# A change to a kernel

A Trainium2 kernel in Tile. Each change is traced through the code before it is run; then its result is given, and at the end why.

## The inputs

From the reference program:

~~~python
D_MODEL = 2048
BATCH = 1
SEQ = 2048
DEPTH = 1
D_MIX = D_MODEL
C_CONV = D_MIX // 2
HEAD_DIM = 64
N_HEADS = (D_MIX - C_CONV) // HEAD_DIM
N_KV = 2
GROUP = N_HEADS // N_KV
ATTN_W = N_HEADS * HEAD_DIM
KV_W = N_KV * HEAD_DIM
CONV_WIDTH = 31
WINDOW = 128
BLOCK = 128
LN_EPS = 1e-5
NEG_INF = -1e30
DEEPNORM_ALPHA = (2 * DEPTH) ** 0.25
DEEPNORM_BETA = (8 * DEPTH) ** -0.25
SPLIT_SIZES = (C_CONV, C_CONV, C_CONV, ATTN_W, KV_W, KV_W, ATTN_W)
D_IN = sum(SPLIT_SIZES)
SPLIT_POINTS = tuple(int(p) for p in np.cumsum(SPLIT_SIZES)[:-1])
kernel_name = "hybrid_conformer_conv_swa_sink_deepnorm"
_drawn_inputs = setup_inputs
def setup_inputs(seed: int = 0) -> dict:
    key = jax.random.key(seed)
    ks = jax.random.split(key, 12)
    f32 = jnp.float32
    x = jax.random.normal(ks[0], (BATCH, SEQ, D_MODEL), f32)
    w_in = jax.random.normal(ks[1], (DEPTH, D_MODEL, D_IN), f32) * D_MODEL ** -0.5
    b_in = jax.random.normal(ks[2], (DEPTH, D_IN), f32) * 0.02
    conv_w = jax.random.normal(ks[3], (DEPTH, CONV_WIDTH, C_CONV), f32) * CONV_WIDTH ** -0.5
    conv_b = jax.random.normal(ks[4], (DEPTH, C_CONV), f32) * 0.02
    conv_ln_g = 1.0 + 0.1 * jax.random.normal(ks[5], (DEPTH, C_CONV), f32)
    conv_ln_b = 0.02 * jax.random.normal(ks[6], (DEPTH, C_CONV), f32)
    sinks = 0.5 * jax.random.normal(ks[7], (DEPTH, N_HEADS), f32)
    w_out = (jax.random.normal(ks[8], (DEPTH, D_MIX, D_MODEL), f32)
             * D_MIX ** -0.5 * DEEPNORM_BETA)
    b_out = jax.random.normal(ks[9], (DEPTH, D_MODEL), f32) * 0.02
    ln_g = 1.0 + 0.1 * jax.random.normal(ks[10], (DEPTH, D_MODEL), f32)
    ln_b = 0.02 * jax.random.normal(ks[11], (DEPTH, D_MODEL), f32)
    return {"x": x, "w_in": w_in, "b_in": b_in, "conv_w": conv_w, "conv_b": conv_b,
            "conv_ln_g": conv_ln_g, "conv_ln_b": conv_ln_b, "sinks": sinks,
            "w_out": w_out, "b_out": b_out, "ln_g": ln_g, "ln_b": ln_b}
def setup_inputs(seed=0):
    import zlib
    import numpy as np
    out = dict(_drawn_inputs(seed))
    spreads = {}
    factors = {'b_in': 8.0,
     'conv_b': 8.0,
     'conv_ln_g': 3.658,
     'conv_ln_b': 8.0,
     'sinks': 8.0,
     'b_out': 3.325,
     'ln_b': 2.926}
    for name, (base, spread) in spreads.items():
        noise = np.random.default_rng([zlib.crc32(name.encode()), seed]).standard_normal(out[name].shape)
        drawn = base * np.exp(spread * noise) if base else spread * noise
        out[name] = __import__('jax').numpy.asarray(drawn.astype(out[name].dtype))
    for name, factor in factors.items():
        out[name] = (out[name] * factor).astype(out[name].dtype)
    return out
~~~

## The kernel

This version passes the check below.

~~~python
from collections import deque
import concourse.bass as bass
import concourse.tile as tile
from concourse import mybir
from concourse.masks import make_identity, make_lower_triangular, make_upper_triangular
from concourse._compat import with_exitstack
F32 = mybir.dt.float32
F32R = mybir.dt.float32r
I32 = mybir.dt.int32
U32 = mybir.dt.uint32
AF = mybir.ActivationFunctionType
ALU = mybir.AluOpType
AX = mybir.AxisListType
P = 128
S = 2048
D = 2048
CC = 1024
NH = 16
HD = 64
TAPS = 31
EPS = 1e-5
ALPHA = 2.0 ** 0.25
NEG = -1e30
SC = 512
NCH = S // SC
NB = SC // P
KT = D // P
NSLOT = 71
O_BIN, O_CW, O_CB, O_CG, O_CBE, O_SK = 0, 42, 42 + 248, 298, 306, 314
NCONST = 330
def col_tiles():
    order = [("k", 0), ("v", 0)]
    for r in range(4):
        order += [("cval", 2 * r), ("cglu", 2 * r), ("ag", 2 * r), ("ag", 2 * r + 1)]
        order += [("cval", 2 * r + 1), ("cglu", 2 * r + 1), ("q", 2 * r), ("q", 2 * r + 1)]
    order += [("cgate", j) for j in range(8)]
    return order
@with_exitstack
def hybrid_layer_kernel(ctx, tc, x, xT, w_in, w_out, consts, b_out, ln_g, ln_b, out):
    nc = tc.nc
    V, A, G, T = nc.vector, nc.scalar, nc.gpsimd, nc.tensor
    ORDER = col_tiles()
    const = ctx.enter_context(tc.tile_pool(name="const", bufs=1))
    slots = ctx.enter_context(tc.tile_pool(name="slots", bufs=NSLOT))
    wraw = ctx.enter_context(tc.tile_pool(name="wraw", bufs=3))
    wspl = ctx.enter_context(tc.tile_pool(name="wspl", bufs=3))
    hpool = ctx.enter_context(tc.tile_pool(name="hpool", bufs=3))
    small = ctx.enter_context(tc.tile_pool(name="small", bufs=4))
    ps_acc = ctx.enter_context(tc.tile_pool(name="ps_acc", bufs=4, space=bass.MemoryType.PSUM))
    ps_sc = ctx.enter_context(tc.tile_pool(name="ps_sc", bufs=1, space=bass.MemoryType.PSUM))
    ps_pt = ctx.enter_context(tc.tile_pool(name="ps_pt", bufs=1, space=bass.MemoryType.PSUM))
    ps_pv = ctx.enter_context(tc.tile_pool(name="ps_pv", bufs=1, space=bass.MemoryType.PSUM))
    def slot(name, dt=F32):
        return slots.tile([P, 512], dt, tag="slot", name=name)
    def acc_bank(name):
        return ps_acc.tile([P, 512], F32, tag="acc", name=name)
    cst = const.tile([P, NCONST], F32, name="cst")
    A.dma_start(out=cst, in_=consts)
    ident = const.tile([P, P], F32, name="ident")
    make_identity(nc, ident)
    m_le = const.tile([P, P], F32, name="m_le")
    make_upper_triangular(nc, m_le, val=1.0, diag=True)
    m_gt = const.tile([P, P], F32, name="m_gt")
    make_lower_triangular(nc, m_gt, val=1.0, diag=False)
    m_jgt = const.tile([P, P], F32, name="m_jgt")
    make_upper_triangular(nc, m_jgt, val=1.0, diag=False)
    ones = const.tile([P, P], F32, name="ones")
    G.memset(ones, 1.0 / CC)
    negc = const.tile([P, 1], F32, name="negc")
    G.memset(negc, NEG)
    half = const.tile([P, 42 + 16], F32, name="half")
    V.tensor_scalar(out=half[:, 0:42], in0=cst[:, O_BIN:O_BIN + 42], scalar1=0.5, scalar2=None, op0=ALU.mult)
    V.tensor_scalar(out=half[:, 42:58], in0=cst[:, O_CG:O_CG + 16], scalar1=0.5, scalar2=None, op0=ALU.mult)
    nsink = const.tile([P, 16], F32, name="nsink")
    V.tensor_scalar(out=nsink, in0=cst[:, O_SK:O_SK + 16], scalar1=-1.0, scalar2=None, op0=ALU.mult)
    carry = const.tile([P, 8, 30], F32, name="carry")
    G.memset(carry, 0.0)
    kh = const.tile([P, 5 * P], F32R, name="kh")
    kl = const.tile([P, 5 * P], F32R, name="kl")
    G.memset(kh[:, 4 * P:5 * P].bitcast(F32), 0.0)
    G.memset(kl[:, 4 * P:5 * P].bitcast(F32), 0.0)
    vt = const.tile([P, 5, 2, 192], F32R, name="vt")
    G.memset(vt.bitcast(F32), 0.0)
    def bc(t):
        return t.unsqueeze(1).broadcast_to([P, 4, P])
    def bin_col(t):
        return cst[:, O_BIN + t:O_BIN + t + 1]
    def copy(dst, src):
        A.activation(out=dst, in_=src, func=AF.Copy)
    def lo_part(eng, dst, src, hi):
        eng.tensor_tensor(out=dst, in0=src, in1=hi.bitcast(F32), op=ALU.subtract)
    def rsqrt_steps(v, y, tmp):
        st = [
            lambda: V.tensor_scalar(out=tmp.bitcast(I32), in0=v.bitcast(I32), scalar1=1, scalar2=None,
                                    op0=ALU.logical_shift_right),
            lambda: V.tensor_scalar(out=y.bitcast(I32), in0=tmp.bitcast(I32), scalar1=-1, scalar2=1597463007,
                                    op0=ALU.mult, op1=ALU.add),
        ]
        for _ in range(3):
            st += [
                lambda: V.tensor_tensor(out=tmp, in0=v, in1=y, op=ALU.mult),
                lambda: V.tensor_tensor(out=tmp, in0=tmp, in1=y, op=ALU.mult),
                lambda: V.tensor_scalar(out=tmp, in0=tmp, scalar1=-0.5, scalar2=1.5, op0=ALU.mult, op1=ALU.add),
                lambda: V.tensor_tensor(out=y, in0=y, in1=tmp, op=ALU.mult),
            ]
        return st
    def half_silu_parts(src, scale, bias, name):
        u, t = slot(name + "u"), slot(name + "t")
        A.activation(out=u, in_=src, func=AF.Identity, scale=scale, bias=bias)
        A.activation(out=t, in_=src, func=AF.Tanh, scale=scale, bias=bias)
        return u, t
    def silu_mul(dst, u, t):
        V.scalar_tensor_tensor(out=dst, in0=t, scalar=1.0, in1=u, op0=ALU.add, op1=ALU.mult)
    xs = {}
    ys = {}
    bg = deque()
    st = {}
    def run_bg(n):
        for _ in range(min(n, len(bg))):
            bg.popleft()()
    def load_x(c, i):
        t = wraw.tile([P, 1024], F32, tag="raw", name=f"xr{c}_{i}")
        nc.sync.dma_start(out=t, in_=xT[c, i])
        return t
    def split_x(c, i, t):
        for kk in range(2):
            hi, lo = slot(f"xh{c}_{i}_{kk}", F32R), slot(f"xl{c}_{i}_{kk}", F32R)
            src = t[:, kk * 512:(kk + 1) * 512]
            copy(hi, src)
            lo_part(V, lo, src, hi)
            xs[c, 2 * i + kk] = (hi, lo)
    def conv_steps(c, j, h):
        def wt(t):
            return cst[:, O_CW + j * TAPS + t:O_CW + j * TAPS + t + 1]
        r = {}
        def first():
            r[0] = acc_bank(f"cv0_{c}_{j}")
            V.tensor_scalar(out=r[0], in0=h[:, 0:SC], scalar1=wt(0), scalar2=cst[:, O_CB + j:O_CB + j + 1],
                            op0=ALU.mult, op1=ALU.add)
        def second():
            r[1] = acc_bank(f"cv1_{c}_{j}")
            V.tensor_scalar(out=r[1], in0=h[:, 1:1 + SC], scalar1=wt(1), scalar2=None, op0=ALU.mult)
        def tap(t):
            def f():
                a = r[t % 2]
                o = a
                if t == TAPS - 2:
                    o = r["tmp"] = slot(f"cvt_{c}_{j}")
                V.scalar_tensor_tensor(out=o, in0=h[:, t:t + SC], scalar=wt(t), in1=a, op0=ALU.mult, op1=ALU.add)
            return f
        def last():
            a = st["conv", j] = slot(f"conv{c}_{j}")
            V.tensor_tensor(out=a, in0=r["tmp"], in1=r[0], op=ALU.add)
            if j == 0:
                st["csum"] = a
            else:
                s = slot(f"csum{c}_{j}")
                G.tensor_tensor(out=s, in0=st["csum"], in1=a, op=ALU.add)
                st["csum"] = s
        return [first, second] + [tap(t) for t in range(2, TAPS)] + [last]
    def mean_bcast(src, name):
        ps = acc_bank(name)
        T.matmul(ps, ones, src, start=True, stop=True)
        return ps
    def conv_mean(c):
        ps = mean_bcast(st["csum"], f"mu{c}")
        mu = slot(f"mus{c}")
        copy(mu, ps)
        def sub(j):
            def f():
                a = st["conv", j]
                V.tensor_tensor(out=a, in0=a, in1=mu, op=ALU.subtract)
                q = slot(f"sq{c}_{j}")
                A.activation(out=q, in_=a, func=AF.Square)
                if j == 0:
                    st["vsum"] = q
                else:
                    s = slot(f"vsum{c}_{j}")
                    G.tensor_tensor(out=s, in0=st["vsum"], in1=q, op=ALU.add)
                    st["vsum"] = s
            return f
        bg.extend(sub(j) for j in range(8))
    def conv_var(c):
        ps = mean_bcast(st["vsum"], f"var{c}")
        v, y, tmp = slot(f"v{c}"), slot(f"rstd{c}"), slot(f"nt{c}")
        V.tensor_scalar(out=v, in0=ps, scalar1=EPS, scalar2=None, op0=ALU.add)
        bg.extend(rsqrt_steps(v, y, tmp))
        def fin(j):
            def f():
                a = st["conv", j]
                V.tensor_tensor(out=a, in0=a, in1=y, op=ALU.mult)
                u, t = half_silu_parts(a, half[:, 42 + j:43 + j], half[:, 50 + j:51 + j], f"cn{c}_{j}")
                silu_mul(u, u, t)
                bg_late.append((c, j, u))
                hi, lo = slot(f"ych{c}_{j}", F32R), slot(f"ycl{c}_{j}", F32R)
                V.tensor_tensor(out=u, in0=u, in1=st["gate", j], op=ALU.mult)
                copy(hi, u)
                lo_part(V, lo, u, hi)
                ys[c, 8 + j] = (hi, lo)
            return f
        bg_late = []
        bg.extend(fin(j) for j in range(8))
    def att_scores(c, r, b):
        sc = ps_sc.tile([P, 4, 256], F32, tag="sc", name=f"sc{c}_{r}_{b}")
        for kv in range(2):
            rows = slice(kv * HD, (kv + 1) * HD)
            for i in range(2):
                qh, ql = st["q", 2 * r + i]
                parts = [(qh, kh), (qh, kl), (ql, kh)]
                for n, (l, m) in enumerate(parts):
                    T.matmul(sc[:, kv * 2 + i, :], l[rows, b * P:(b + 1) * P], m[rows, b * P:b * P + 256],
                             start=(n == 0), stop=(n == 2))
        pr = slot(f"pr{c}_{r}_{b}")
        p3 = pr.rearrange("p (u j) -> p u j", u=4)
        copy(p3, sc[:, :, P:256])
        if c == 0 and b == 0:
            V.copy_predicated(out=p3, mask=bc(m_jgt).bitcast(U32), data=negc.unsqueeze(2).broadcast_to([P, 4, P]))
        else:
            V.copy_predicated(out=p3, mask=bc(m_jgt).bitcast(U32), data=sc[:, :, 0:P])
        sm = small.tile([P, 5, 4], F32, tag="sm", name=f"sm{c}_{r}_{b}")
        V.tensor_reduce(out=sm[:, 0, :], in_=p3, op=ALU.max, axis=AX.X)
        V.scalar_tensor_tensor(out=sm[:, 1, :], in0=sm[:, 0, :], scalar=-(HD ** -0.5), in1=nsink[:, 4 * r:4 * r + 4],
                               op0=ALU.mult, op1=ALU.min)
        V.tensor_tensor(out=sm[:, 2, :], in0=sm[:, 1, :], in1=cst[:, O_SK + 4 * r:O_SK + 4 * r + 4], op=ALU.add)
        for u in range(4):
            A.activation(out=p3[:, u, :], in_=p3[:, u, :], func=AF.Exp, scale=HD ** -0.5, bias=sm[:, 1, u:u + 1],
                         accum_out=sm[:, 3, u:u + 1])
        A.activation(out=sm[:, 4, :], in_=sm[:, 2, :], func=AF.Exp)
        V.tensor_tensor(out=sm[:, 3, :], in0=sm[:, 3, :], in1=sm[:, 4, :], op=ALU.add)
        V.reciprocal(out=sm[:, 0, :], in_=sm[:, 3, :])
        V.tensor_tensor(out=p3, in0=p3, in1=sm[:, 0, :].unsqueeze(2).broadcast_to([P, 4, P]), op=ALU.mult)
        st["p", r, b] = pr
    def att_transpose(c, r, b):
        pr = st.pop(("p", r, b))
        pt = ps_pt.tile([P, 4, P], F32, tag="pt", name=f"pt{c}_{r}_{b}")
        for u in range(4):
            T.transpose(out=pt[:, u, :], in_=pr[:, u * P:(u + 1) * P], identity=ident)
        res = []
        for n, m in (("c", m_le), ("u", m_gt)):
            if n == "u" and c == 0 and b == 0:
                continue
            raw = slot(f"pm{n}{c}_{r}_{b}")
            hi, lo = slot(f"ph{n}{c}_{r}_{b}", F32R), slot(f"pl{n}{c}_{r}_{b}", F32R)
            V.tensor_tensor(out=raw.rearrange("p (u j) -> p u j", u=4), in0=pt, in1=bc(m), op=ALU.mult)
            copy(hi, raw)
            lo_part(G, lo, raw, hi)
            res.append((hi, lo))
        st["pm", r, b] = res
    def att_values(c, r, b):
        res = st.pop(("pm", r, b))
        pv = ps_pv.tile([P, 256], F32, tag="pv", name=f"pv{c}_{r}_{b}")
        mm = []
        for n, (hi, lo) in enumerate(res):
            blk = b + 1 - n
            for kv in range(2):
                cols = slice(kv * 64, kv * 64 + P)
                mv = slice(kv * 256, kv * 256 + 256)
                mm += [(vt[:, blk, 0, cols], hi[:, mv]), (vt[:, blk, 0, cols], lo[:, mv]),
                       (vt[:, blk, 1, cols], hi[:, mv])]
        for n, (l, m) in enumerate(mm):
            T.matmul(pv, l, m, start=(n == 0), stop=(n == len(mm) - 1))
        cols = slice(b * P, (b + 1) * P)
        for i in range(2):
            e = 2 * r + i
            if b == 0:
                ys[c, e] = (slot(f"yah{c}_{e}", F32R), slot(f"yal{c}_{e}", F32R))
            hi, lo = ys[c, e]
            o = small.tile([P, P], F32, tag="o", name=f"o{c}_{e}_{b}")
            V.tensor_tensor(out=o, in0=pv[:, i * P:(i + 1) * P], in1=st["ag", e][:, cols], op=ALU.mult)
            copy(hi[:, cols], o)
            lo_part(V, lo[:, cols], o, hi[:, cols])
    def evac_in(c, t, kind, j, ps):
        b1, bh = bin_col(t), half[:, t:t + 1]
        if kind == "cval":
            u = st["u"] = slot(f"gu{c}_{j}")
            A.activation(out=u, in_=ps, func=AF.Identity, scale=0.5, bias=bh)
        elif kind == "cglu":
            g = slot(f"gt{c}_{j}")
            A.activation(out=g, in_=ps, func=AF.Tanh, scale=0.5, bias=bh)
            h = hpool.tile([P, SC + 30], F32, tag="h", name=f"h{c}_{j}")
            G.tensor_copy(out=h[:, 0:30], in_=carry[:, j, :])
            silu_mul(h[:, 30:30 + SC], st["u"], g)
            G.tensor_copy(out=carry[:, j, :], in_=h[:, SC:SC + 30])
            bg.extend(conv_steps(c, j, h))
        elif kind == "k":
            copy(kh[:, 0:P], kh[:, 4 * P:5 * P].bitcast(F32))
            copy(kl[:, 0:P], kl[:, 4 * P:5 * P].bitcast(F32))
            A.activation(out=kh[:, P:5 * P], in_=ps, func=AF.Identity, bias=b1)
            V.scalar_tensor_tensor(out=kl[:, P:5 * P], in0=ps, scalar=b1, in1=kh[:, P:5 * P].bitcast(F32),
                                   op0=ALU.add, op1=ALU.subtract)
        elif kind == "q":
            hi, lo = slot(f"qh{c}_{j}", F32R), slot(f"ql{c}_{j}", F32R)
            A.activation(out=hi, in_=ps, func=AF.Identity, bias=b1)
            V.scalar_tensor_tensor(out=lo, in0=ps, scalar=b1, in1=hi.bitcast(F32), op0=ALU.add, op1=ALU.subtract)
            st["q", j] = (hi, lo)
        elif kind == "v":
            raw = slot(f"vraw{c}")
            A.activation(out=raw, in_=ps, func=AF.Identity, bias=b1)
            copy(vt[:, 0], vt[:, 4].bitcast(F32))
            pt = ps_pt.tile([P, 4, P], F32, tag="pt", name=f"vT{c}")
            for b in range(NB):
                T.transpose(out=pt[:, b, :], in_=raw[:, b * P:(b + 1) * P], identity=ident)
            for kv in range(2):
                d = slice(kv * 128, kv * 128 + 64)
                src = pt[:, :, kv * 64:(kv + 1) * 64]
                copy(vt[:, 1:5, 0, d], src)
                V.tensor_tensor(out=vt[:, 1:5, 1, d], in0=src, in1=vt[:, 1:5, 0, d].bitcast(F32), op=ALU.subtract)
        else:
            u, g = half_silu_parts(ps, 0.5, bh, f"{kind}{c}_{j}")
            silu_mul(u, u, g)
            st["ag" if kind == "ag" else "gate", j] = u
    def bcast_row(src, d, name):
        t = slot(name)
        nc.sync.dma_start(out=t, in_=src[d * 512:(d + 1) * 512].partition_broadcast(P))
        return t
    def evac_out(c, d, s, ps):
        z = st["z", c, s, d] = slot(f"z{c}_{s}_{d}")
        V.scalar_tensor_tensor(out=z, in0=st["xn", s], scalar=ALPHA, in1=ps, op0=ALU.mult, op1=ALU.add)
        V.tensor_tensor(out=z, in0=z, in1=st["bo"], op=ALU.add)
        if d == 0:
            st["bn", c, s] = small.tile([P, 4, 6], F32, tag="bn", name=f"bn{c}_{s}", bufs=8)
        V.bn_stats(out=st["bn", c, s][:, d, :], in_=z)
    def out_norm(c):
        mv = small.tile([P, 4, 2], F32, tag="mv", name=f"mv{c}", bufs=2)
        w = small.tile([P, 4, 4], F32, tag="w", name=f"w{c}", bufs=2)
        steps = [lambda s=s: V.bn_aggr(out=mv[:, s, :], in_=st["bn", c, s]) for s in range(4)]
        steps.append(lambda: V.tensor_scalar(out=w[:, 0, :], in0=mv[:, :, 1], scalar1=EPS, scalar2=None, op0=ALU.add))
        steps += rsqrt_steps(w[:, 0, :], w[:, 1, :], w[:, 2, :])
        steps.append(lambda: V.scalar_tensor_tensor(out=w[:, 3, :], in0=mv[:, :, 0], scalar=-1.0, in1=w[:, 1, :],
                                                    op0=ALU.mult, op1=ALU.mult))
        def all_small():
            for f in steps:
                f()
            st["g", 0], st["b", 0] = bcast_row(ln_g, 0, f"g{c}_0"), bcast_row(ln_b, 0, f"b{c}_0")
        def fin(d, s):
            def f():
                if s == 0 and d < 3:
                    st["g", d + 1] = bcast_row(ln_g, d + 1, f"g{c}_{d + 1}")
                    st["b", d + 1] = bcast_row(ln_b, d + 1, f"b{c}_{d + 1}")
                z = st["z", c, s, d]
                A.activation(out=z, in_=z, func=AF.Identity, scale=w[:, 1, s:s + 1], bias=w[:, 3, s:s + 1])
                V.tensor_tensor(out=z, in0=z, in1=st["g", d], op=ALU.mult)
                G.tensor_tensor(out=z, in0=z, in1=st["b", d], op=ALU.add)
                r = c * SC + s * P
                G.dma_start(out=out[r:r + P, d * 512:(d + 1) * 512], in_=z)
            return f
        return [all_small] + [fin(d, s) for d in range(4) for s in range(4)]
    steps = []
    for c in range(NCH):
        for t, (kind, j) in enumerate(ORDER):
            for hf in range(2):
                steps.append(("in", c, t, kind, j, hf))
        for d in range(4):
            for p in range(8):
                steps.append(("out", c, d, p))
    raws, splits = {}, {}
    def load_w(n):
        if n >= len(steps):
            return
        s = steps[n]
        t = wraw.tile([P, 1024], F32, tag="raw", name=f"wr{n}")
        nc.sync.dma_start(out=t, in_=w_in[s[2], s[5]] if s[0] == "in" else w_out[s[2], s[3]])
        raws[n] = t
    def split_w(n):
        if n >= len(steps):
            return
        t = raws.pop(n)
        hi = wspl.tile([P, 1024], F32R, tag="wh", name=f"wh{n}")
        lo = wspl.tile([P, 1024], F32R, tag="wl", name=f"wl{n}")
        copy(hi, t)
        lo_part(G, lo, t, hi)
        splits[n] = (hi, lo)
    att = {}
    per = 84 + 32
    for c in range(NCH):
        base = c * per
        for r in range(4):
            t0 = base + 2 * (2 + 8 * (r + 1))
            for b in range(NB):
                gap = 4 if r < 3 else 3
                for k, f in enumerate((att_scores, att_transpose, att_values)):
                    att.setdefault(t0 + gap * b + 1 + 2 * k, []).append((f, c, r, b))
        att.setdefault(base + 76, []).append((conv_mean, c))
        att.setdefault(base + 80, []).append((conv_var, c))
    for i in range(8):
        split_x(0, i, load_x(0, i))
        if i == 5:
            load_w(0)
    split_w(0)
    load_w(1)
    split_w(1)
    load_w(2)
    xraw = {}
    ps = None
    for n, s in enumerate(steps):
        load_w(n + 3)
        split_w(n + 2)
        for f, *args in att.get(n, []):
            if f in (conv_mean, conv_var):
                run_bg(len(bg))
            f(*args)
        hi, lo = splits.pop(n)
        if s[0] == "in":
            _, c, t, kind, j, hf = s
            if hf == 0:
                ps = acc_bank(f"in{c}_{t}")
            for k in range(8):
                xh, xl = xs[c, hf * 8 + k]
                cols = slice(k * P, (k + 1) * P)
                T.matmul(ps, hi[:, cols], xh, start=(hf == 0 and k == 0), stop=False)
                T.matmul(ps, hi[:, cols], xl, start=False, stop=False)
                T.matmul(ps, lo[:, cols], xh, start=False, stop=(hf == 1 and k == 7))
            if hf == 1:
                evac_in(c, t, kind, j, ps)
            run_bg(5)
        else:
            _, c, d, p = s
            if d == 0 and p == 0:
                run_bg(len(bg))
            if p == 0:
                st["acc"] = [acc_bank(f"out{c}_{d}_{i}") for i in range(4)]
            if p == 2:
                st["bo"] = bcast_row(b_out, d, f"bo{c}_{d}")
            if 2 <= p < 6:
                xn = st["xn", p - 2] = slot(f"xn{c}_{d}_{p - 2}")
                r = c * SC + (p - 2) * P
                nc.sync.dma_start(out=xn, in_=x[r:r + P, d * 512:(d + 1) * 512])
            pi = d * 8 + p
            if c + 1 < NCH:
                if 22 <= pi < 30:
                    xraw[pi - 22] = load_x(c + 1, pi - 22)
                if pi >= 24:
                    split_x(c + 1, pi - 24, xraw.pop(pi - 24))
            for kk in range(2):
                k = 2 * p + kk
                yh, yl = ys[c, k]
                wh, wl = hi[:, kk * 512:(kk + 1) * 512], lo[:, kk * 512:(kk + 1) * 512]
                for i in range(4):
                    a = st["acc"][i]
                    cols = slice(i * P, (i + 1) * P)
                    T.matmul(a, yh[:, cols], wh, start=(k == 0), stop=False)
                    T.matmul(a, yh[:, cols], wl, start=False, stop=False)
                    T.matmul(a, yl[:, cols], wh, start=False, stop=(k == KT - 1))
            if p == 7:
                for i in range(4):
                    evac_out(c, d, i, st["acc"][i])
                if d == 3:
                    bg.extend(out_norm(c))
    run_bg(len(bg))
_ARRAYS = ["x", "xT", "w_in", "w_out", "consts", "b_out", "ln_g", "ln_b"]
def _layout(i):
    import numpy as np
    x = i["x"][0]
    xT = x.T.reshape(8, 2, P, NCH, SC).transpose(3, 0, 2, 1, 4).reshape(NCH, 8, P, 2 * SC)
    def head_pair(base, j):
        return list(range(base + 64 * j, base + 64 * j + 64)) + list(range(base + 64 * (j + 8), base + 64 * (j + 8) + 64))
    start = {"cval": 0, "cglu": 1024, "cgate": 2048, "k": 4096, "v": 4224}
    cols = []
    for kind, j in col_tiles():
        if kind in ("q", "ag"):
            cols += head_pair(3072 if kind == "q" else 4352, j)
        else:
            cols += list(range(start[kind] + P * j, start[kind] + P * (j + 1)))
    cols = np.array(cols)
    w_in = i["w_in"][0][:, cols].reshape(2, 8, P, 42, P).transpose(3, 0, 2, 1, 4).reshape(42, 2, P, 1024)
    rows = []
    for j in range(8):
        rows += head_pair(CC, j)
    rows = np.array(rows + list(range(CC)))
    w_out = i["w_out"][0][rows].reshape(8, 2, P, 4, 512).transpose(3, 0, 2, 1, 4).reshape(4, 8, P, 1024)
    sinks = i["sinks"][0]
    order = [2 * r + p + 8 * kv for r in range(4) for kv in range(2) for p in range(2)]
    def per_channel(a):
        return a.reshape(8, P).T
    consts = np.concatenate([
        i["b_in"][0][cols].reshape(42, P).T,
        i["conv_w"][0].T.reshape(8, P, TAPS).transpose(1, 0, 2).reshape(P, 8 * TAPS),
        per_channel(i["conv_b"][0]), per_channel(i["conv_ln_g"][0]), per_channel(i["conv_ln_b"][0]),
        np.broadcast_to(sinks[order], (P, NH))], axis=1)
    return {"x": x, "xT": xT, "w_in": w_in, "w_out": w_out, "consts": consts,
            "b_out": i["b_out"][0], "ln_g": i["ln_g"][0], "ln_b": i["ln_b"][0]}
def kernel(**inputs):
    import numpy as _np
    import concourse.bacc as _bacc
    import concourse.tile as _tile
    from concourse import mybir as _mybir
    from concourse.bass_utils import run_bass_kernel_spmd as _run
    data = _layout({k: _np.asarray(v) for k, v in inputs.items()})
    nc = _bacc.Bacc("TRN2", target_bir_lowering=False, num_devices=1)
    arrays, args = {}, []
    for name in _ARRAYS:
        a = _np.ascontiguousarray(data[name])
        arrays[f"in_{name}_dram"] = a
        args.append(nc.dram_tensor(f"in_{name}_dram", a.shape, _mybir.dt.from_np(a.dtype), kind="ExternalInput").ap())
    o = nc.dram_tensor("out_0_dram", (S, D), _mybir.dt.float32, kind="ExternalOutput").ap()
    with _tile.TileContext(nc) as tc:
        hybrid_layer_kernel(tc, *args, o)
    r = _run(nc, [arrays], core_ids=[0])
    return _np.asarray(r.results[0]["out_0_dram"]).reshape(1, S, D)
~~~

## The check

Each version is built for the chip and then run in the instruction-level simulator with its race detector on. The run must end, and the outputs must be finite and agree with the reference within bounds. A version can fail by a data race, a semaphore race, a deadlock, NaN or inf, wrong values, a read of memory that it has not written, or a refusal by the build. The simulator fills memory that was never written with NaN and refuses most reads of bytes that still belong to an earlier tile. Tile gives a tile its slot at its first write; tiles of one tag take their slots in the order in which the code first writes them, while other ready work may be reordered; a deadlock over slots is found when the kernel is built. The race detector takes semaphore waits and drains, with what follows from them, as order. Queue order serves between TensorE's matmuls and transposes, except in the row-tile case below; on another engine it does not order a compute instruction's write after an earlier compute instruction's read, whatever the distance. It also counts as data races, when nothing orders them, two engines on one PSUM bank and 32-partition quadrant, reads included; two matmuls from different row tiles of one tiling mode into one bank and quadrant; and two Pool instructions in which different Q7 cores both read or both write the same 16 partitions, the cores being counted from each operand's start partition. A wait on an engine's compute instruction covers its earlier compute instructions. Most reads of SBUF or PSUM bytes last written under another tensor's name are refused, padding included.

## Change 1, to the kernel above

~~~diff
--- before.py
+++ after.py
@@ -25,7 +25,7 @@
 NCH = S // SC
 NB = SC // P
 KT = D // P
-NSLOT = 71
+NSLOT = 69
 O_BIN, O_CW, O_CB, O_CG, O_CBE, O_SK = 0, 42, 42 + 248, 298, 306, 314
 NCONST = 330
 def col_tiles():
@@ -36,7 +36,7 @@
     order += [("cgate", j) for j in range(8)]
     return order
 @with_exitstack
-def hybrid_layer_kernel(ctx, tc, x, xT, w_in, w_out, consts, b_out, ln_g, ln_b, out):
+def hybrid_layer_kernel(ctx, tc, x, xT, w_first, w_in, w_out, consts, b_out, ln_g, ln_b, out):
     nc = tc.nc
     V, A, G, T = nc.vector, nc.scalar, nc.gpsimd, nc.tensor
     ORDER = col_tiles()
@@ -75,11 +75,11 @@
     V.tensor_scalar(out=nsink, in0=cst[:, O_SK:O_SK + 16], scalar1=-1.0, scalar2=None, op0=ALU.mult)
     carry = const.tile([P, 8, 30], F32, name="carry")
     G.memset(carry, 0.0)
-    kh = const.tile([P, 5 * P], F32R, name="kh")
+    ks = [const.tile([P, 5 * P], F32R, name=f"ks{kv}") for kv in range(2)]
     kl = const.tile([P, 5 * P], F32R, name="kl")
-    G.memset(kh[:, 4 * P:5 * P].bitcast(F32), 0.0)
-    G.memset(kl[:, 4 * P:5 * P].bitcast(F32), 0.0)
-    vt = const.tile([P, 5, 2, 192], F32R, name="vt")
+    for t in (*ks, kl):
+        G.memset(t[:, 4 * P:5 * P].bitcast(F32), 0.0)
+    vt = const.tile([P, 5, 3, P], F32R, name="vt")
     G.memset(vt.bitcast(F32), 0.0)
     def bc(t):
         return t.unsqueeze(1).broadcast_to([P, 4, P])
@@ -205,11 +205,10 @@
         for kv in range(2):
             rows = slice(kv * HD, (kv + 1) * HD)
             for i in range(2):
-                qh, ql = st["q", 2 * r + i]
-                parts = [(qh, kh), (qh, kl), (ql, kh)]
-                for n, (l, m) in enumerate(parts):
-                    T.matmul(sc[:, kv * 2 + i, :], l[rows, b * P:(b + 1) * P], m[rows, b * P:b * P + 256],
-                             start=(n == 0), stop=(n == 2))
+                qs = st["q", 2 * r + i][kv]
+                o = sc[:, kv * 2 + i, :]
+                T.matmul(o, qs[:, b * P:(b + 1) * P], ks[kv][:, b * P:b * P + 256], start=True, stop=False)
+                T.matmul(o, qs[rows, b * P:(b + 1) * P], kl[rows, b * P:b * P + 256], start=False, stop=True)
         pr = slot(f"pr{c}_{r}_{b}")
         p3 = pr.rearrange("p (u j) -> p u j", u=4)
         copy(p3, sc[:, :, P:256])
@@ -248,27 +247,32 @@
         st["pm", r, b] = res
     def att_values(c, r, b):
         res = st.pop(("pm", r, b))
-        pv = ps_pv.tile([P, 256], F32, tag="pv", name=f"pv{c}_{r}_{b}")
-        mm = []
-        for n, (hi, lo) in enumerate(res):
-            blk = b + 1 - n
-            for kv in range(2):
-                cols = slice(kv * 64, kv * 64 + P)
-                mv = slice(kv * 256, kv * 256 + 256)
-                mm += [(vt[:, blk, 0, cols], hi[:, mv]), (vt[:, blk, 0, cols], lo[:, mv]),
-                       (vt[:, blk, 1, cols], hi[:, mv])]
-        for n, (l, m) in enumerate(mm):
-            T.matmul(pv, l, m, start=(n == 0), stop=(n == len(mm) - 1))
+        pv = ps_pv.tile([P, 2, 256], F32, tag="pv", name=f"pv{c}_{r}_{b}")
+        for kv in range(2):
+            mv = slice(kv * 256, kv * 256 + 256)
+            mm = []
+            for n, (hi, lo) in enumerate(res):
+                v = vt[:, b + 1 - n]
+                mm.append((pv[:, kv, :], v[:, kv, :], hi[:, mv]))
+                mm.append((pv[0:HD, 0, :], v[:, 0, 0:HD], lo[:, mv]) if kv == 0 else
+                          (pv[:, 1, :], v[:, 2, :], lo[:, mv]))
+            for n, (o, l, m) in enumerate(mm):
+                T.matmul(o, l, m, start=(n == 0), stop=(n == len(mm) - 1))
+        o = small.tile([P, 2, P], F32, tag="o", name=f"o{c}_{r}_{b}")
+        of = o.rearrange("p i q -> p (i q)")
         cols = slice(b * P, (b + 1) * P)
+        for kv in range(2):
+            rows, other = slice(kv * HD, (kv + 1) * HD), slice((1 - kv) * HD, (2 - kv) * HD)
+            copy(of[rows], pv[other, kv, :])
+            V.tensor_tensor(out=of[rows], in0=of[rows], in1=pv[rows, kv, :], op=ALU.add)
         for i in range(2):
             e = 2 * r + i
             if b == 0:
                 ys[c, e] = (slot(f"yah{c}_{e}", F32R), slot(f"yal{c}_{e}", F32R))
             hi, lo = ys[c, e]
-            o = small.tile([P, P], F32, tag="o", name=f"o{c}_{e}_{b}")
-            V.tensor_tensor(out=o, in0=pv[:, i * P:(i + 1) * P], in1=st["ag", e][:, cols], op=ALU.mult)
-            copy(hi[:, cols], o)
-            lo_part(V, lo[:, cols], o, hi[:, cols])
+            V.tensor_tensor(out=o[:, i, :], in0=o[:, i, :], in1=st["ag", e][:, cols], op=ALU.mult)
+            copy(hi[:, cols], o[:, i, :])
+            lo_part(V, lo[:, cols], o[:, i, :], hi[:, cols])
     def evac_in(c, t, kind, j, ps):
         b1, bh = bin_col(t), half[:, t:t + 1]
         if kind == "cval":
@@ -283,16 +287,22 @@
             G.tensor_copy(out=carry[:, j, :], in_=h[:, SC:SC + 30])
             bg.extend(conv_steps(c, j, h))
         elif kind == "k":
-            copy(kh[:, 0:P], kh[:, 4 * P:5 * P].bitcast(F32))
-            copy(kl[:, 0:P], kl[:, 4 * P:5 * P].bitcast(F32))
-            A.activation(out=kh[:, P:5 * P], in_=ps, func=AF.Identity, bias=b1)
-            V.scalar_tensor_tensor(out=kl[:, P:5 * P], in0=ps, scalar=b1, in1=kh[:, P:5 * P].bitcast(F32),
-                                   op0=ALU.add, op1=ALU.subtract)
+            for t in (*ks, kl):
+                copy(t[:, 0:P], t[:, 4 * P:5 * P].bitcast(F32))
+            for kv in range(2):
+                rows = slice(kv * HD, (kv + 1) * HD)
+                for dst in (rows, slice((1 - kv) * HD, (2 - kv) * HD)):
+                    A.activation(out=ks[kv][dst, P:5 * P], in_=ps[rows], func=AF.Identity, bias=b1[rows])
+                V.scalar_tensor_tensor(out=kl[rows, P:5 * P], in0=ps[rows], scalar=b1[rows],
+                                       in1=ks[kv][rows, P:5 * P].bitcast(F32), op0=ALU.add, op1=ALU.subtract)
         elif kind == "q":
-            hi, lo = slot(f"qh{c}_{j}", F32R), slot(f"ql{c}_{j}", F32R)
-            A.activation(out=hi, in_=ps, func=AF.Identity, bias=b1)
-            V.scalar_tensor_tensor(out=lo, in0=ps, scalar=b1, in1=hi.bitcast(F32), op0=ALU.add, op1=ALU.subtract)
-            st["q", j] = (hi, lo)
+            st["q", j] = [slot(f"q{kv}_{c}_{j}", F32R) for kv in range(2)]
+            for kv in range(2):
+                qs = st["q", j][kv]
+                rows, other = slice(kv * HD, (kv + 1) * HD), slice((1 - kv) * HD, (2 - kv) * HD)
+                A.activation(out=qs[rows], in_=ps[rows], func=AF.Identity, bias=b1[rows])
+                V.scalar_tensor_tensor(out=qs[other], in0=ps[rows], scalar=b1[rows], in1=qs[rows].bitcast(F32),
+                                       op0=ALU.add, op1=ALU.subtract)
         elif kind == "v":
             raw = slot(f"vraw{c}")
             A.activation(out=raw, in_=ps, func=AF.Identity, bias=b1)
@@ -301,10 +311,12 @@
             for b in range(NB):
                 T.transpose(out=pt[:, b, :], in_=raw[:, b * P:(b + 1) * P], identity=ident)
             for kv in range(2):
-                d = slice(kv * 128, kv * 128 + 64)
-                src = pt[:, :, kv * 64:(kv + 1) * 64]
-                copy(vt[:, 1:5, 0, d], src)
-                V.tensor_tensor(out=vt[:, 1:5, 1, d], in0=src, in1=vt[:, 1:5, 0, d].bitcast(F32), op=ALU.subtract)
+                src = pt[:, :, kv * HD:(kv + 1) * HD]
+                hi, lo = vt[:, 1:5, kv, kv * HD:(kv + 1) * HD], vt[:, 1:5, kv, (1 - kv) * HD:(2 - kv) * HD]
+                copy(hi, src)
+                if kv == 1:
+                    copy(vt[:, 1:5, 2, HD:P], src)
+                V.tensor_tensor(out=lo, in0=src, in1=hi.bitcast(F32), op=ALU.subtract)
         else:
             u, g = half_silu_parts(ps, 0.5, bh, f"{kind}{c}_{j}")
             silu_mul(u, u, g)
@@ -315,41 +327,49 @@
         return t
     def evac_out(c, d, s, ps):
         z = st["z", c, s, d] = slot(f"z{c}_{s}_{d}")
-        V.scalar_tensor_tensor(out=z, in0=st["xn", s], scalar=ALPHA, in1=ps, op0=ALU.mult, op1=ALU.add)
-        V.tensor_tensor(out=z, in0=z, in1=st["bo"], op=ALU.add)
+        V.tensor_tensor(out=z, in0=ps, in1=st["xn", s], op=ALU.add)
         if d == 0:
             st["bn", c, s] = small.tile([P, 4, 6], F32, tag="bn", name=f"bn{c}_{s}", bufs=8)
         V.bn_stats(out=st["bn", c, s][:, d, :], in_=z)
+    def norm_small(c, ss):
+        n = len(ss)
+        mv = small.tile([P, 4, 2], F32, tag="mv", name=f"mv{c}_{ss[0]}")
+        w = small.tile([P, 4, 4], F32, tag="w", name=f"w{c}_{ss[0]}")
+        for k, s in enumerate(ss):
+            V.bn_aggr(out=mv[:, k, :], in_=st["bn", c, s])
+        V.tensor_scalar(out=w[:, 0, 0:n], in0=mv[:, 0:n, 1], scalar1=EPS, scalar2=None, op0=ALU.add)
+        for f in rsqrt_steps(w[:, 0, 0:n], w[:, 1, 0:n], w[:, 2, 0:n]):
+            f()
+        V.scalar_tensor_tensor(out=w[:, 3, 0:n], in0=mv[:, 0:n, 0], scalar=-1.0, in1=w[:, 1, 0:n],
+                               op0=ALU.mult, op1=ALU.mult)
+        for k, s in enumerate(ss):
+            st["nrm", s] = (w[:, 1, k:k + 1], w[:, 3, k:k + 1])
+    def load_gb(c, d):
+        st["g", d], st["b", d] = bcast_row(ln_g, d, f"g{c}_{d}"), bcast_row(ln_b, d, f"b{c}_{d}")
+    def norm_unit(c, s, d, eng, dma):
+        z = st["z", c, s, d]
+        rstd, nmr = st["nrm", s]
+        A.activation(out=z, in_=z, func=AF.Identity, scale=rstd, bias=nmr)
+        V.tensor_tensor(out=z, in0=z, in1=st["g", d], op=ALU.mult)
+        eng.tensor_tensor(out=z, in0=z, in1=st["b", d], op=ALU.add)
+        r = c * SC + s * P
+        dma.dma_start(out=out[r:r + P, d * 512:(d + 1) * 512], in_=z)
     def out_norm(c):
-        mv = small.tile([P, 4, 2], F32, tag="mv", name=f"mv{c}", bufs=2)
-        w = small.tile([P, 4, 4], F32, tag="w", name=f"w{c}", bufs=2)
-        steps = [lambda s=s: V.bn_aggr(out=mv[:, s, :], in_=st["bn", c, s]) for s in range(4)]
-        steps.append(lambda: V.tensor_scalar(out=w[:, 0, :], in0=mv[:, :, 1], scalar1=EPS, scalar2=None, op0=ALU.add))
-        steps += rsqrt_steps(w[:, 0, :], w[:, 1, :], w[:, 2, :])
-        steps.append(lambda: V.scalar_tensor_tensor(out=w[:, 3, :], in0=mv[:, :, 0], scalar=-1.0, in1=w[:, 1, :],
-                                                    op0=ALU.mult, op1=ALU.mult))
-        def all_small():
-            for f in steps:
-                f()
-            st["g", 0], st["b", 0] = bcast_row(ln_g, 0, f"g{c}_0"), bcast_row(ln_b, 0, f"b{c}_0")
+        def first():
+            norm_small(c, range(4))
+            load_gb(c, 0)
         def fin(d, s):
             def f():
                 if s == 0 and d < 3:
-                    st["g", d + 1] = bcast_row(ln_g, d + 1, f"g{c}_{d + 1}")
-                    st["b", d + 1] = bcast_row(ln_b, d + 1, f"b{c}_{d + 1}")
-                z = st["z", c, s, d]
-                A.activation(out=z, in_=z, func=AF.Identity, scale=w[:, 1, s:s + 1], bias=w[:, 3, s:s + 1])
-                V.tensor_tensor(out=z, in0=z, in1=st["g", d], op=ALU.mult)
-                G.tensor_tensor(out=z, in0=z, in1=st["b", d], op=ALU.add)
-                r = c * SC + s * P
-                G.dma_start(out=out[r:r + P, d * 512:(d + 1) * 512], in_=z)
+                    load_gb(c, d + 1)
+                norm_unit(c, s, d, G, G)
             return f
-        return [all_small] + [fin(d, s) for d in range(4) for s in range(4)]
+        return [first] + [fin(d, s) for d in range(4) for s in range(4)]
     steps = []
     for c in range(NCH):
-        for t, (kind, j) in enumerate(ORDER):
-            for hf in range(2):
-                steps.append(("in", c, t, kind, j, hf))
+        steps += [("first", c, p) for p in range(8)]
+        for t in range(4, len(ORDER)):
+            steps += [("in", c, t, *ORDER[t], hf) for hf in range(2)]
         for d in range(4):
             for p in range(8):
                 steps.append(("out", c, d, p))
@@ -359,7 +379,8 @@
             return
         s = steps[n]
         t = wraw.tile([P, 1024], F32, tag="raw", name=f"wr{n}")
-        nc.sync.dma_start(out=t, in_=w_in[s[2], s[5]] if s[0] == "in" else w_out[s[2], s[3]])
+        src = {"first": lambda: w_first[s[2]], "in": lambda: w_in[s[2] - 4, s[5]], "out": lambda: w_out[s[2], s[3]]}
+        nc.sync.dma_start(out=t, in_=src[s[0]]())
         raws[n] = t
     def split_w(n):
         if n >= len(steps):
@@ -382,34 +403,68 @@
                     att.setdefault(t0 + gap * b + 1 + 2 * k, []).append((f, c, r, b))
         att.setdefault(base + 76, []).append((conv_mean, c))
         att.setdefault(base + 80, []).append((conv_var, c))
-    for i in range(8):
-        split_x(0, i, load_x(0, i))
-        if i == 5:
-            load_w(0)
+    xraw = {}
+    ps = None
+    def mm3(o, lh, ll, mh, ml, start, stop):
+        T.matmul(o, lh, mh, start=start, stop=False)
+        T.matmul(o, lh, ml, start=False, stop=False)
+        T.matmul(o, ll, mh, start=False, stop=stop)
+    def out_mm(c, p, kk, i, hi, lo):
+        k = 2 * p + kk
+        yh, yl = ys[c, k]
+        w, cols = slice(kk * 512, (kk + 1) * 512), slice(i * P, (i + 1) * P)
+        mm3(st["acc"][i], yh[:, cols], yl[:, cols], hi[:, w], lo[:, w], k == 0, k == KT - 1)
+    xraw[0] = load_x(0, 0)
+    load_w(0)
+    xraw[1] = load_x(0, 1)
+    split_x(0, 0, xraw.pop(0))
     split_w(0)
     load_w(1)
-    split_w(1)
-    load_w(2)
-    xraw = {}
-    ps = None
     for n, s in enumerate(steps):
-        load_w(n + 3)
-        split_w(n + 2)
+        c = s[1]
+        if c == 0 and s[0] == "first":
+            i = s[2]
+            if i < 7:
+                split_x(0, i + 1, xraw.pop(i + 1))
+                split_w(n + 1)
+            if i < 6:
+                xraw[i + 2] = load_x(0, i + 2)
+            load_w(n + 2)
+            if i == 7:
+                load_w(n + 3)
+                split_w(n + 1)
+                split_w(n + 2)
+        else:
+            load_w(n + 3)
+            split_w(n + 2)
         for f, *args in att.get(n, []):
             if f in (conv_mean, conv_var):
                 run_bg(len(bg))
             f(*args)
-        hi, lo = splits.pop(n)
-        if s[0] == "in":
+        if s[0] == "first":
+            p = s[2]
+            hi, lo = splits.pop(n)
+            if p == 0:
+                st["acc"] = [acc_bank(f"in{c}_{t}") for t in range(4)]
+            for kk in range(2):
+                k = 2 * p + kk
+                xh, xl = xs[c, k]
+                for t in range(4):
+                    cols = slice((2 * t + kk) * P, (2 * t + kk + 1) * P)
+                    mm3(st["acc"][t], hi[:, cols], lo[:, cols], xh, xl, k == 0, k == KT - 1)
+            if p == 7:
+                for t in range(4):
+                    evac_in(c, t, *ORDER[t], st["acc"][t])
+            run_bg(3)
+        elif s[0] == "in":
             _, c, t, kind, j, hf = s
+            hi, lo = splits.pop(n)
             if hf == 0:
                 ps = acc_bank(f"in{c}_{t}")
             for k in range(8):
                 xh, xl = xs[c, hf * 8 + k]
                 cols = slice(k * P, (k + 1) * P)
-                T.matmul(ps, hi[:, cols], xh, start=(hf == 0 and k == 0), stop=False)
-                T.matmul(ps, hi[:, cols], xl, start=False, stop=False)
-                T.matmul(ps, lo[:, cols], xh, start=False, stop=(hf == 1 and k == 7))
+                mm3(ps, hi[:, cols], lo[:, cols], xh, xl, hf == 0 and k == 0, hf == 1 and k == 7)
             if hf == 1:
                 evac_in(c, t, kind, j, ps)
             run_bg(5)
@@ -425,29 +480,43 @@
                 xn = st["xn", p - 2] = slot(f"xn{c}_{d}_{p - 2}")
                 r = c * SC + (p - 2) * P
                 nc.sync.dma_start(out=xn, in_=x[r:r + P, d * 512:(d + 1) * 512])
+            if 4 <= p:
+                xn = st["xn", p - 4]
+                V.scalar_tensor_tensor(out=xn, in0=xn, scalar=ALPHA, in1=st["bo"], op0=ALU.mult, op1=ALU.add)
             pi = d * 8 + p
             if c + 1 < NCH:
                 if 22 <= pi < 30:
                     xraw[pi - 22] = load_x(c + 1, pi - 22)
                 if pi >= 24:
                     split_x(c + 1, pi - 24, xraw.pop(pi - 24))
-            for kk in range(2):
-                k = 2 * p + kk
-                yh, yl = ys[c, k]
-                wh, wl = hi[:, kk * 512:(kk + 1) * 512], lo[:, kk * 512:(kk + 1) * 512]
-                for i in range(4):
-                    a = st["acc"][i]
-                    cols = slice(i * P, (i + 1) * P)
-                    T.matmul(a, yh[:, cols], wh, start=(k == 0), stop=False)
-                    T.matmul(a, yh[:, cols], wl, start=False, stop=False)
-                    T.matmul(a, yl[:, cols], wh, start=False, stop=(k == KT - 1))
-            if p == 7:
-                for i in range(4):
-                    evac_out(c, d, i, st["acc"][i])
-                if d == 3:
-                    bg.extend(out_norm(c))
+            if c + 1 < NCH or d < 3:
+                hi, lo = splits.pop(n)
+                for kk in range(2):
+                    for i in range(4):
+                        out_mm(c, p, kk, i, hi, lo)
+                if p == 7:
+                    for i in range(4):
+                        evac_out(c, d, i, st["acc"][i])
+                    if d == 3:
+                        bg.extend(out_norm(c))
+            elif p < 5:
+                hi, lo = splits.pop(n)
+                for kk in range(2):
+                    for i in range(4):
+                        out_mm(c, p, kk, i, hi, lo)
+            elif p == 7:
+                for d2 in range(4):
+                    load_gb(c, d2)
+                for i, q in [(0, 5), (0, 6), (1, 5), (1, 6), (0, 7), (1, 7), (2, 5), (2, 6), (2, 7), (3, 5), (3, 6), (3, 7)]:
+                    for kk in range(2):
+                        out_mm(c, q, kk, i, *splits[n - 7 + q])
+                    if q == 7:
+                        evac_out(c, d, i, st["acc"][i])
+                        norm_small(c, [i])
+                        for d2 in range(4):
+                            norm_unit(c, i, d2, G if d2 % 2 == 0 else V, nc.sync)
     run_bg(len(bg))
-_ARRAYS = ["x", "xT", "w_in", "w_out", "consts", "b_out", "ln_g", "ln_b"]
+_ARRAYS = ["x", "xT", "w_first", "w_in", "w_out", "consts", "b_out", "ln_g", "ln_b"]
 def _layout(i):
     import numpy as np
     x = i["x"][0]
@@ -462,7 +531,9 @@
         else:
             cols += list(range(start[kind] + P * j, start[kind] + P * (j + 1)))
     cols = np.array(cols)
-    w_in = i["w_in"][0][:, cols].reshape(2, 8, P, 42, P).transpose(3, 0, 2, 1, 4).reshape(42, 2, P, 1024)
+    w = i["w_in"][0][:, cols]
+    w_first = w[:, :4 * P].reshape(8, 2, P, 4, P).transpose(0, 2, 3, 1, 4).reshape(8, P, 1024)
+    w_in = w[:, 4 * P:].reshape(2, 8, P, 38, P).transpose(3, 0, 2, 1, 4).reshape(38, 2, P, 1024)
     rows = []
     for j in range(8):
         rows += head_pair(CC, j)
@@ -477,7 +548,7 @@
         i["conv_w"][0].T.reshape(8, P, TAPS).transpose(1, 0, 2).reshape(P, 8 * TAPS),
         per_channel(i["conv_b"][0]), per_channel(i["conv_ln_g"][0]), per_channel(i["conv_ln_b"][0]),
         np.broadcast_to(sinks[order], (P, NH))], axis=1)
-    return {"x": x, "xT": xT, "w_in": w_in, "w_out": w_out, "consts": consts,
+    return {"x": x, "xT": xT, "w_first": w_first, "w_in": w_in, "w_out": w_out, "consts": consts,
             "b_out": i["b_out"][0], "ln_g": i["ln_g"][0], "ln_b": i["ln_b"][0]}
 def kernel(**inputs):
     import numpy as _np
~~~

### Trace

1. The hunks in order.
- `NSLOT` goes from 71 to 69 (tag `slot`, 2 KiB each).
- New DRAM input `w_first`.
- `kh` becomes `ks[0]`, `ks[1]`; `vt` becomes `[P, 5, 3, P]`.
- `att_scores`: two matmuls per unit into `sc` (2 banks) instead of three.
- `att_values`: `pv` fills its bank as `[P, 2, 256]`, and `o` doubles.
- `evac_in`: for k and q half-partition writes, some moved by 64 partitions; for v, column halves of the new `vt`.
- `evac_out`: ALPHA and bias move onto `xn`. The norm is split into `norm_small`, `load_gb`, `norm_unit`.
- Steps: 8 `first` steps with four `acc` banks replace tiles 0 to 3; `wraw` and `wspl` start-up is rewritten.
- Output loop: last chunk, d=3 holds p=5..7 and finishes per row block.
- `_layout`: `w_first`, and `w_in` with 38 tiles.

2. SBUF bytes per partition before. Constants: 1320 + 5·512 + 4 + 232 + 64 + 960 + 5120 + 7680 = 17940. Slots 145408, `wraw` 12288, `wspl` 24576, `h` 6504, small 320+2048+768+64+128 = 3328. Total 210044. Changes: slots −4096, third k tile +2560, `vt` 7680 again, `o` +2048, `mv` and `w` with 4 buffers +192. New total 210748, against about 212992 usable (the Trainium skill's SBUF size table: 224 less 16 KiB). It fits with about 1,900 bytes left. PSUM stays 4+2+1+1 = 8 banks.

3. Step numbering. A chunk has 8 + 38·2 = 84 input steps, and tile t≥4 starts at 8+2(t−4) = 2t, as before. `per = 84 + 32` and every `att` key still hold. The last attention key is 68+9+5 = 82.

4. Do 69 slots suffice? Near the end of the input phase, at step 77 `att_transpose` for r=3, b=2 comes first. Live: xs 32, attention ys 16, conv 8, mu 1, vsum 1 (subs 0 to 4 ran at 76), gates 4 (69, 71, 73, 75), ag 2: 64. The four q tiles are last read by the b=3 score matmuls. Those write only `sc`, free once `pr` of b=2 is copied, so they need no new slot and may go ahead. The transpose then needs hi, lo of "c" and raw, hi, lo of "u": 64+5 = 69. It fits exactly.

5. Neighbouring points. Step 75, `pr` b=2 with q held: 32+16+8+3+csum 1+ag 2+q 4+1 = 67. Step 77, sub 5: 64 + gate 1 + sq + sum = 67, once the b=2 values (no slots needed) have run. Step 80, transpose b=3: 32+16+8+1+6+2 = 65, plus 5 = 70. Is that a cycle? The xs tiles are last read by tile 41's matmuls, which need `acc` banks, not slots. `var`, `in40`, `in41` hold three of four banks with `in39` evacuated at 79, so they can finish and release xs. The constant 71 had the same shape at step 81 (73 in code order). No cycle found.

6. Other phases. Output d=3: ys 32−4p plus xs 4(p+1) is 36, z 12, xn 4, bo 1: 53. The `first` steps of c≥1: xs 32, z 16, up to 4 g/b: 52; `run_bg(3)` drains 17 closures within 6 steps. Last chunk p=7: ys 12, z 12, xn 4, g/b 8, bo 1: 37.

7. `acc` banks. At p=0 of `first`, the four output banks were evacuated at the previous p=7, and `bg` holds only `out_norm`, which takes none. At step 7 four evacuations precede `run_bg(3)`, where cv0 and cv1 take two banks; in4 is the third live. This closes.

8. Start-up pools. `wraw` (3): x0, w0, x1, then w1 after x0 is split. Step i splits x(i+1), w(n+1), then loads x(i+2), w(n+2). At i=7: loads 9 and 10 while w8 is held, three raws; splits 8 and 9 join 7, three in `wspl`. Step 8 loads 11 and splits 10. Every index is loaded once before its split. For the tail, p=5 makes split p7 beside p5 and p6: three, p4 being done. `splits[n - 7 + q]` names p5..p7.

9. Layout. `w_first` is (p, P, t, kk, P), so column (2t+kk)·128 matches `cols`. `w_in[s[2] - 4, s[5]]` is tile minus 4 and half. `xs[c, 2p+kk]` matches the 8×2 split of rows.

10. Scores. `ks[kv]` holds hi k of head kv in both halves; `qs` has hi in `rows`, lo in `other`. The first matmul gives qh·kh + ql·kh, the second qh·kl over 64 rows. All three terms are present. Both parts of `ks` columns P:5P are written, 0:P is copied from 4P:5P, memset first. Each group finishes before the next start in its bank, so cleared bits do no harm.

11. Is there a row-tile race in `sc`? A 128-row matmul and a 64-row one at row 64 share bank 1. The check names different row tiles of one tiling mode; these are of two modes. The two 64-row tiles go to different banks (kv=0 to bank 0, kv=1 to bank 1). By the check's words queue order serves, though this mix is new and carries the main doubt.

12. Values. For kv=0, `v[:, 0, :]` is [hi|lo]: rows 0:64 get hi·ph, 64:128 lo·ph; the second matmul adds hi·pl on 0:64. For kv=1 the halves swap, and `vt[..., 2, 0:64]` is zero from the memset, so adding to all rows is right. kv=1's start clears bits only after kv=0's group is complete. Partitions 64:128 of kv=0 end without a stop, but `last_mm` has no effect. Then `of[rows] = pv[other] + pv[rows]`, the right sum.

13. Operands. The ScalarE copy shifts by 64 partitions, a quadrant-aligned start. The VectorE add has one PSUM and one SBUF input. In q, in1 and scalar both start at `rows`; only the output differs. ScalarE and VectorE both read `pv` and `ps`, and Tile serializes same-bank pairs.

14. Output. xn s is loaded at p=s+2, scaled at p=s+4 with `bo` from p=2, and read after p=7: ALPHA·x + b + ps, as before. `norm_small(c, [i])` uses width-1 slices and four `w` buffers for four blocks. `t` is reused in the k branch after `b1` is taken.

15. Weighing. No step yields a certain fault. The tightest places are the exact 69 at step 77, closed by the score matmuls needing no slot, and the mixed row modes in `sc`, closed by the words "of one tiling mode". The riskiest new access is `T.matmul(o, qs[rows, ...], kl[rows, ...])` after the full-height matmul. The forecast is a pass, with a slot deadlock as the next likeliest.

Verdict before the run: it passes the check (chance of passing: 80 in 100).

### Result

The version deadlocked.

~~~text
DeadlockException: Deadlock detected!
Tile h1_3_7001 (needed by I-7002, InstTensorCopy from kernel.py::285) is waiting for a slot of tag 'h' of pool 'hpool' (bufs=3); all of that tag's slots are held by h1_0_5934, h1_1_6232, h1_2_6575.
Tile plu0_3_1_3778 (needed by I-3781, InstTensorTensor from kernel.py::91) is waiting for a slot of tag 'slot' of pool 'slots' (bufs=69); all of that tag's slots are held by ag0_6u_2924, ag0_7u_3017, cgate0_0u_3562, cgate0_1u_3644, cgate0_2u_3754, conv0_0_721, conv0_1_1045, conv0_2_1461, conv0_3_1885, conv0_4_2301, conv0_5_2725, conv0_6_3141, conv0_7_3568, phc0_3_1_3771, phu0_3_1_3777, plc0_3_1_3772, pmu0_3_1_3776, q0_0_6_3346, q0_0_7_3440, q1_0_6_3347, q1_0_7_3441, xh0_0_0_130, xh0_0_1_134, xh0_1_0_144, xh0_1_1_148, xh0_2_0_188, xh0_2_1_192, xh0_3_0_228, xh0_3_1_232, xh0_4_0_268, xh0_4_1_272, [cut]
Tile sc0_3_3_4017 (needed by I-4018, InstMatmult from kernel.py::210) is waiting for a slot of tag 'sc' of pool 'ps_sc' (bufs=1); all of that tag's slots are held by sc0_3_2_3813.
Tile wh83_4182 (needed by I-4184, InstActivation from kernel.py::89) is waiting for a slot of tag 'wh' of pool 'wspl' (bufs=3); all of that tag's slots are held by wh80_4013, wh81_4068, wh82_4123.
Tile wr86_4286 (needed by I-4287, InstDMACopy from kernel.py::383) is waiting for a slot of tag 'raw' of pool 'wraw' (bufs=3); all of that tag's slots are held by wr83_4121, wr84_4180, wr85_4220.
If the tiles on a line above must be live at the same time, raise bufs= for their tag or give some of them another tag.
  line 567, in kernel: with _tile.TileContext(nc) as tc:
~~~

## Trying a fix

The slot line says `plu0_3_1`, the fifth tile of `att_transpose` for r=3, b=1 (step 74), finds all 69 slots held. Recounted, with the cut part likely the remaining `xs` and `ys`: `xs` 32, attention `ys` 16, `conv` 8, gates 3, `q` 4, `ag` 2, then `phc`, `plc`, `pmu`, `phu`; plu would be the 70th. `csum0_7` is absent, likely released by an early mean matmul. The b=1 values need plu; the `pr` of b=2 queues behind it, so `sc0_3_2` stays held, `sc0_3_3` waits and the `q` tiles stay. `NSLOT = 69` set this off. A repair must supply a 70th slot. Shrinking the rest by the same 2048 bytes keeps the space total: `o` doubled to 1 KiB, and two buffers serve it.

~~~diff
--- before.py
+++ after.py
@@ -26,5 +26,5 @@
 NB = SC // P
 KT = D // P
-NSLOT = 69
+NSLOT = 70
 O_BIN, O_CW, O_CB, O_CG, O_CBE, O_SK = 0, 42, 42 + 248, 298, 306, 314
 NCONST = 330
@@ -259,5 +259,5 @@
             for n, (o, l, m) in enumerate(mm):
                 T.matmul(o, l, m, start=(n == 0), stop=(n == len(mm) - 1))
-        o = small.tile([P, 2, P], F32, tag="o", name=f"o{c}_{r}_{b}")
+        o = small.tile([P, 2, P], F32, tag="o", name=f"o{c}_{r}_{b}", bufs=2)
         of = o.rearrange("p i q -> p (i q)")
         cols = slice(b * P, (b + 1) * P)
~~~

Step 74 now fits at 70, after which the b=1 values free four slots and `pr` of b=2 follows. Step 77 needs 69 and the b=3 transpose at step 80 exactly 70. Space stays at 210748 bytes. Two `o` buffers likely add no cycle, since at b=1 to b=3 an `o` is released by work that needs no later slot. The counts have no spare, and the mixed row heights in `sc` have not yet met the race detector, so a hidden second fault remains possible. Chance of passing: 77 in 100.

The patched version stopped with an error in the simulator.

~~~text
RuntimeError: I-1179: start=True matmul into pv0_0_0_1176 clears the has_written bits of its PSUM bank on partitions 0-127 while an accumulation group is still open there (no stop=True yet): that group's next start=False matmul would overwrite its partial sums instead of accumulating
~~~

### A second try, on top of the first

The run shows that the slot deadlock is gone: the build ends, and the simulator now meets a fault that it hid. In `att_values`, pv0_0_0 has its kv=0 group opened by `v[:, 0, :]` on partitions 0 to 127, but the matmul with `stop` writes only `pv[0:HD, 0, :]`. Partitions 64 to 127 stay open when kv=1 issues `start=True` into the same bank. Step 12 passed this over on the ground that `last_mm` has no effect. With kv=1's `start=True` kept in that bank, the group must first end on all the partitions it began on. At c=0, b=0 it has just two matmuls, so reordering cannot help; the second must be full width. With `v[:, 0, :]`, which is [hi|lo], it adds lo·pl to the lower-order half, a true term of the product. The kv=1 group is full width already, as are the groups in `sc`.

~~~diff
--- before.py
+++ after.py
@@ -255,5 +255,5 @@
                 v = vt[:, b + 1 - n]
                 mm.append((pv[:, kv, :], v[:, kv, :], hi[:, mv]))
-                mm.append((pv[0:HD, 0, :], v[:, 0, 0:HD], lo[:, mv]) if kv == 0 else
+                mm.append((pv[:, 0, :], v[:, 0, :], lo[:, mv]) if kv == 0 else
                           (pv[:, 1, :], v[:, 2, :], lo[:, mv]))
             for n, (o, l, m) in enumerate(mm):
~~~

Every kv=0 group now starts and stops on 0 to 127, so the kv=1 start finds none open. The added term completes (hi+lo)·(ph+pl), and no tile, slot or space total changes; both halves of `v[:, 0, :]` are written before use. What remains is whatever the early stop still hides, such as the tail of the last chunk. Chance of passing: 82 in 100.

The patched version passed the check.

The run confirms that 70 slots build and every `pv` group now closes; unproven are each hunk alone, and the patched version was not run on a chip. It cures the slot fault, keeping one of the two slots saved and giving up two `o` buffers of overlap.

Try 1 guessed the unlisted holders; its "fifth tile" is the sixth written. "must supply a 70th slot" and "must be full width" overstate: fewer live tiles, or a closing matmul with the zero block `v[:, 2, 0:HD]`, might do.

## Why change 1 failed

The rule, stated with the check: tiles of one tag are first written in code order, so a waiting tile holds back every later one. The constant 71 held the 71 tiles of step 74 even in code order. It did not cover every count in code order: at step 77 that is 73, and there the early score matmuls of b=3 free the four `q` tiles.

The second rule comes from the simulator's message: as the message puts it, a `start=True` matmul may not clear its bank's bits on partitions where an accumulation group is still open (no `stop=True` yet). Before the change, each `pv` tile held one full-width group. The early clear did no harm to finished sums. So the second patch mends no sum that a chip would have got wrong: it meets the simulator's rule on open groups, and it also adds the small lo·pl term.

On a chip. The build stops while the instructions are being ordered, so no program exists and nothing reaches a chip.

The trace in hindsight. Steps 4 and 5 went wrong on the slots. Step 4 says "It fits exactly" for step 77, and step 5 visits 75, 77 and 80, but neither visits step 74, the transpose of b=1. In code order the live set there is 32+16+8+1+3+2+4, or 66, and five transpose tiles make 71. Early release of `csum` leaves 70, which the patched version has. Step 5's count of 67 for step 75 leaves out the hi and lo tiles of b=1, which in code order stay live until the values at 76 and make 71. Those values need no new slot and can run ahead once the transpose of b=1 has its tiles, so step 75 alone would not block.

The relief argued for `q` in step 4 needs `pr` of b=2 to have a slot already. That holds at 77 but not at 74.

The drop from 71 to 69 came with no fewer live tiles: `q` still takes four slots, and the transpose still peaks at five. Step 15 ranked a slot deadlock second but rested the closure on step 77 alone.

Step 12 saw that partitions 64:128 of kv=0 end without a stop and set it aside because `last_mm` has no effect. That is true of the chip, as the Trainium skill's PSUM page says, but the simulator follows open groups and refuses the next start.

To carry over. When a change lowers the `bufs` of a shared tag, count the live tiles in code order at every scheduled multi-tile burst (here, among others, each `att_transpose` of the last round). Credit an early release only if its reader needs no later slot of the same tag. When matmuls of one group differ in width, check that the stop has reached every partition the start opened before another start clears the same bank there.
